# The Chain helper that links an engine's dependent instructions through one semaphore

A Trainium2 kernel in raw Bass, reviewed for correctness before it was run.

## The reference

~~~python
import math
import jax, jax.numpy as jnp
from jax import lax
import numpy as np
D_MODEL = 1024
BATCH = 1
SEQ = 1024
DEPTH = 2
DEC_BATCH = 8
DEC_SEQ = 16
PAST_LEN = 256
CHUNK = 64
Q_BLOCK = 128
HEAD_DIM = 64
FOX_HEADS = 4
FOX_DIM = FOX_HEADS * HEAD_DIM
FORGET_BIAS_INIT = 3.0
MLA_HEADS = 8
MLA_NOPE = 64
MLA_ROPE = 32
MLA_V = 64
MLA_Q_RANK = 256
MLA_KV_RANK = 128
MLA_DIM = MLA_HEADS * MLA_V
ROPE_THETA = 10000.0
SWA_HEADS = 4
SWA_KV_HEADS = 2
SWA_DIM = SWA_HEADS * HEAD_DIM
WINDOW = 128
WINDOW_CHUNKS = WINDOW // CHUNK
REL_BUCKETS = 32
REL_MAX_DIST = 128
D_MIX = FOX_DIM + MLA_DIM + SWA_DIM
D_FF = 4 * D_MODEL
SPLIT_SIZES = (FOX_DIM, FOX_DIM, FOX_DIM, FOX_HEADS,
               MLA_Q_RANK, MLA_KV_RANK, MLA_ROPE,
               SWA_DIM, SWA_KV_HEADS * HEAD_DIM, SWA_KV_HEADS * HEAD_DIM)
D_IN = sum(SPLIT_SIZES)
NEG_INF = -1e30
EPS = 1e-6
kernel_name = 'hybrid_fox_mla_swa_stream_step'
def _rmsnorm(x, g):
    x32 = x.astype(jnp.float32)
    y = x32 * lax.rsqrt(jnp.mean(x32 * x32, axis=-1, keepdims=True) + EPS)
    return (y * g.astype(jnp.float32)).astype(x.dtype)
def _rope(x, pos):
    d = x.shape[-1]
    half = d // 2
    inv = ROPE_THETA ** (-2.0 * jnp.arange(half, dtype=jnp.float32) / d)
    ang = pos.astype(jnp.float32)[:, None] * inv[None, :]
    cos, sin = jnp.cos(ang)[:, None, :], jnp.sin(ang)[:, None, :]
    x1, x2 = x[..., :half].astype(jnp.float32), x[..., half:].astype(jnp.float32)
    return jnp.concatenate([x1 * cos - x2 * sin, x1 * sin + x2 * cos], axis=-1).astype(x.dtype)
def _t5_bias(rel, table):
    nb = REL_BUCKETS // 2
    max_exact = nb // 2
    n = jnp.abs(rel)
    n_f = jnp.maximum(n, 1).astype(jnp.float32)
    large = max_exact + (jnp.log(n_f / max_exact) / math.log(REL_MAX_DIST / max_exact)
                         * (nb - max_exact)).astype(jnp.int32)
    large = jnp.minimum(large, nb - 1)
    bucket = jnp.where(rel > 0, nb, 0) + jnp.where(n < max_exact, n, large)
    return jnp.moveaxis(jnp.take(table, bucket, axis=0), -1, 0).astype(jnp.float32)
def _split_cols(z):
    points = []
    acc = 0
    for size in SPLIT_SIZES[:-1]:
        acc += size
        points.append(acc)
    return jnp.split(z, points, axis=-1)
def _mixer_inputs(h, pos, w_in, b_forget, g_q_a, w_uq, g_kv_a):
    b, s, _ = h.shape
    z = jnp.einsum('bsd,de->bse', h, w_in)
    fq, fk, fv, ff, cq, ckv, kr, sq, sk, sv = _split_cols(z)
    logf = jax.nn.log_sigmoid((ff + b_forget).astype(jnp.float32))
    q = jnp.einsum('bsr,re->bse', _rmsnorm(cq, g_q_a), w_uq).reshape(b, s, MLA_HEADS, MLA_NOPE + MLA_ROPE)
    mq = jnp.concatenate([q[..., :MLA_NOPE], _rope(q[..., MLA_NOPE:], pos)], axis=-1)
    ckv_n = _rmsnorm(ckv, g_kv_a)
    kpe = _rope(kr[:, :, None, :], pos)[:, :, 0, :]
    return (fq.reshape(b, s, FOX_HEADS, HEAD_DIM), fk.reshape(b, s, FOX_HEADS, HEAD_DIM),
            fv.reshape(b, s, FOX_HEADS, HEAD_DIM), logf, mq, ckv_n, kpe,
            sq.reshape(b, s, SWA_HEADS, HEAD_DIM), sk.reshape(b, s, SWA_KV_HEADS, HEAD_DIM),
            sv.reshape(b, s, SWA_KV_HEADS, HEAD_DIM))
def _mla_kv(ckv, kpe, w_ukv):
    b, s, _ = ckv.shape
    kv = jnp.einsum('bsr,re->bse', ckv, w_ukv).reshape(b, s, MLA_HEADS, MLA_NOPE + MLA_V)
    k = jnp.concatenate([kv[..., :MLA_NOPE],
                         jnp.broadcast_to(kpe[:, :, None, :], (b, s, MLA_HEADS, MLA_ROPE)).astype(kv.dtype)],
                        axis=-1)
    return k, kv[..., MLA_NOPE:]
def _attend(q, k, v, pos_q, pos_k, frame_causal, cum_q=None, cum_k=None):
    scale = q.shape[-1] ** -0.5
    logits = jnp.einsum('bqhd,bkhd->bhqk', q, k).astype(jnp.float32) * scale
    if cum_q is not None:
        logits = logits + cum_q[..., :, None] - cum_k[..., None, :]
    if frame_causal:
        mask = pos_k[None, :] <= pos_q[:, None]
    else:
        mask = (pos_k[None, :] // CHUNK) <= (pos_q[:, None] // CHUNK)
    p = jax.nn.softmax(jnp.where(mask, logits, NEG_INF), axis=-1)
    return jnp.einsum('bhqk,bkhd->bqhd', p.astype(v.dtype), v)
def _sweep(q, k, v, frame_causal, cum=None):
    b, s = q.shape[0], q.shape[1]
    pos = jnp.arange(s, dtype=jnp.int32)
    cum_t = None if cum is None else cum.transpose(0, 2, 1)
    def block(i):
        start = i * Q_BLOCK
        qb = lax.dynamic_slice_in_dim(q, start, Q_BLOCK, axis=1)
        pq = start + jnp.arange(Q_BLOCK, dtype=jnp.int32)
        cq = None if cum_t is None else lax.dynamic_slice_in_dim(cum_t, start, Q_BLOCK, axis=2)
        return _attend(qb, k, v, pq, pos, frame_causal, cq, cum_t)
    out = lax.map(block, jnp.arange(s // Q_BLOCK, dtype=jnp.int32))
    return jnp.moveaxis(out, 0, 1).reshape(b, s, -1)
def _sink_attend(q, k, v, bias, mask, sinks):
    b, n, tq, h, d = q.shape
    g = h // SWA_KV_HEADS
    qg = q.reshape(b, n, tq, SWA_KV_HEADS, g, d)
    logits = jnp.einsum('bnqkgd,bnskd->bnkgqs', qg, k).astype(jnp.float32) * d ** -0.5
    logits = logits + bias.reshape(SWA_KV_HEADS, g, tq, -1)
    logits = jnp.where(mask[:, None, None], logits, NEG_INF)
    sink = jnp.broadcast_to(sinks.reshape(SWA_KV_HEADS, g)[:, :, None, None].astype(jnp.float32),
                            logits.shape[:-1] + (1,))
    p = jax.nn.softmax(jnp.concatenate([logits, sink], axis=-1), axis=-1)[..., :-1]
    out = jnp.einsum('bnkgqs,bnskd->bnqkgd', p.astype(v.dtype), v)
    return out.reshape(b, n * tq, h * d)
def _swa_prompt(q, k, v, rel_table, sinks):
    b, s, h, d = q.shape
    nc = s // CHUNK
    pad = WINDOW_CHUNKS * CHUNK
    band_len = (WINDOW_CHUNKS + 1) * CHUNK
    def band(t):
        tp = jnp.pad(t, ((0, 0), (pad, 0), (0, 0), (0, 0))).reshape(b, nc + WINDOW_CHUNKS, CHUNK, SWA_KV_HEADS, d)
        return jnp.concatenate([tp[:, j:j + nc] for j in range(WINDOW_CHUNKS + 1)], axis=2)
    kb, vb = band(k), band(v)
    i = jnp.arange(CHUNK, dtype=jnp.int32)
    j = jnp.arange(band_len, dtype=jnp.int32)
    bias = _t5_bias((j[None, :] - pad) - i[:, None], rel_table)
    kpos = jnp.arange(nc, dtype=jnp.int32)[:, None] * CHUNK + j[None, :] - pad
    mask = jnp.broadcast_to((kpos >= 0)[:, None, :], (nc, CHUNK, band_len))
    return _sink_attend(q.reshape(b, nc, CHUNK, h, d), kb, vb, bias, mask, sinks)
def _swa_sample(q, k_new, v_new, cache_k, cache_v, pos_q, rel_table, sinks):
    w = cache_k.shape[1]
    k = jnp.concatenate([cache_k, k_new], axis=1)[:, None]
    v = jnp.concatenate([cache_v, v_new], axis=1)[:, None]
    pos_k = jnp.concatenate([pos_q[0] - w + jnp.arange(w, dtype=jnp.int32), pos_q])
    bias = _t5_bias(pos_k[None, :] - pos_q[:, None], rel_table)
    qc, kc = pos_q // CHUNK, pos_k // CHUNK
    mask = (kc[None, :] <= qc[:, None]) & (kc[None, :] >= qc[:, None] - WINDOW_CHUNKS)
    return _sink_attend(q[:, None], k, v, bias, mask[None], sinks)
def _merge(o_a, o_b, o_c, w_out):
    flat = lambda o: o.reshape(o.shape[0], o.shape[1], -1)
    return jnp.einsum('bse,ed->bsd', jnp.concatenate([flat(o_a), flat(o_b), flat(o_c)], axis=-1), w_out)
def _mlp(h, w_up, w_down):
    a = jnp.square(jax.nn.relu(jnp.einsum('bsd,df->bsf', h, w_up)))
    return jnp.einsum('bsf,fd->bsd', a, w_down)
def setup_inputs(seed: int = 0) -> dict:
    key = jax.random.key(seed)
    ks = jax.random.split(key, 23)
    nrm = lambda k, shape, scale=1.0: scale * jax.random.normal(k, shape, jnp.float32)
    swa_len = min(WINDOW, PAST_LEN)
    return {
        'x_prompt': nrm(ks[0], (BATCH, SEQ, D_MODEL)),
        'x_sample': nrm(ks[1], (DEC_BATCH, DEC_SEQ, D_MODEL)),
        'cache_fox_k': nrm(ks[2], (DEPTH, DEC_BATCH, PAST_LEN, FOX_HEADS, HEAD_DIM)),
        'cache_fox_v': nrm(ks[3], (DEPTH, DEC_BATCH, PAST_LEN, FOX_HEADS, HEAD_DIM)),
        'cache_fox_logf': jax.nn.log_sigmoid(FORGET_BIAS_INIT + nrm(ks[4], (DEPTH, DEC_BATCH, PAST_LEN, FOX_HEADS))),
        'cache_mla_ckv': nrm(ks[5], (DEPTH, DEC_BATCH, PAST_LEN, MLA_KV_RANK)),
        'cache_mla_krope': nrm(ks[6], (DEPTH, DEC_BATCH, PAST_LEN, MLA_ROPE)),
        'cache_swa_k': nrm(ks[7], (DEPTH, DEC_BATCH, swa_len, SWA_KV_HEADS, HEAD_DIM)),
        'cache_swa_v': nrm(ks[8], (DEPTH, DEC_BATCH, swa_len, SWA_KV_HEADS, HEAD_DIM)),
        'w_in': nrm(ks[9], (DEPTH, D_MODEL, D_IN), D_MODEL ** -0.5),
        'b_forget': FORGET_BIAS_INIT + nrm(ks[10], (DEPTH, FOX_HEADS), 0.5),
        'g_q_a': 1.0 + nrm(ks[11], (DEPTH, MLA_Q_RANK), 0.05),
        'w_uq': nrm(ks[12], (DEPTH, MLA_Q_RANK, MLA_HEADS * (MLA_NOPE + MLA_ROPE)), MLA_Q_RANK ** -0.5),
        'g_kv_a': 1.0 + nrm(ks[13], (DEPTH, MLA_KV_RANK), 0.05),
        'w_ukv': nrm(ks[14], (DEPTH, MLA_KV_RANK, MLA_HEADS * (MLA_NOPE + MLA_V)), MLA_KV_RANK ** -0.5),
        'swa_sinks': nrm(ks[15], (DEPTH, SWA_HEADS), 0.5),
        'w_out': nrm(ks[16], (DEPTH, D_MIX, D_MODEL), D_MIX ** -0.5),
        'g_attn': 1.0 + nrm(ks[17], (DEPTH, D_MODEL), 0.05),
        'g_mlp': 1.0 + nrm(ks[18], (DEPTH, D_MODEL), 0.05),
        'w_up': nrm(ks[19], (DEPTH, D_MODEL, D_FF), D_MODEL ** -0.5),
        'w_down': nrm(ks[20], (DEPTH, D_FF, D_MODEL), D_FF ** -0.5),
        'rel_bias': nrm(ks[21], (REL_BUCKETS, SWA_HEADS), 0.5),
        'g_final': 1.0 + nrm(ks[22], (D_MODEL,), 0.05),
    }
def reference(x_prompt, x_sample, cache_fox_k, cache_fox_v, cache_fox_logf, cache_mla_ckv,
              cache_mla_krope, cache_swa_k, cache_swa_v, w_in, b_forget, g_q_a, w_uq, g_kv_a,
              w_ukv, swa_sinks, w_out, g_attn, g_mlp, w_up, w_down, rel_bias, g_final):
    seq = x_prompt.shape[1]
    t_new = x_sample.shape[1]
    past = cache_fox_k.shape[2]
    w_keep = min(WINDOW, seq)
    pos_p = jnp.arange(seq, dtype=jnp.int32)
    pos_s = past + jnp.arange(t_new, dtype=jnp.int32)
    pos_all = jnp.arange(past + t_new, dtype=jnp.int32)
    xp, xs = x_prompt, x_sample
    st_p = [[] for _ in range(7)]
    st_s = [[] for _ in range(7)]
    for l in range(DEPTH):
        proj = (w_in[l], b_forget[l], g_q_a[l], w_uq[l], g_kv_a[l])
        fq, fk, fv, flf, mq, mckv, mkpe, sq, sk, sv = _mixer_inputs(_rmsnorm(xp, g_attn[l]), pos_p, *proj)
        o_a = _sweep(fq, fk, fv, True, jnp.cumsum(flf, axis=1))
        mk, mv = _mla_kv(mckv, mkpe, w_ukv[l])
        o_b = _sweep(mq, mk, mv, False)
        o_c = _swa_prompt(sq, sk, sv, rel_bias, swa_sinks[l])
        xp = xp + _merge(o_a, o_b, o_c, w_out[l])
        xp = xp + _mlp(_rmsnorm(xp, g_mlp[l]), w_up[l], w_down[l])
        for lst, arr in zip(st_p, (fk, fv, flf, mckv, mkpe, sk[:, seq - w_keep:], sv[:, seq - w_keep:])):
            lst.append(arr)
        fq, fk, fv, flf, mq, mckv, mkpe, sq, sk, sv = _mixer_inputs(_rmsnorm(xs, g_attn[l]), pos_s, *proj)
        cum = jnp.cumsum(jnp.concatenate([cache_fox_logf[l].astype(jnp.float32), flf], axis=1), axis=1)
        cum = cum.transpose(0, 2, 1)
        o_a = _attend(fq, jnp.concatenate([cache_fox_k[l], fk], axis=1),
                      jnp.concatenate([cache_fox_v[l], fv], axis=1),
                      pos_s, pos_all, True, cum[:, :, past:], cum)
        mk, mv = _mla_kv(jnp.concatenate([cache_mla_ckv[l], mckv], axis=1),
                         jnp.concatenate([cache_mla_krope[l], mkpe], axis=1), w_ukv[l])
        o_b = _attend(mq, mk, mv, pos_s, pos_all, False)
        o_c = _swa_sample(sq, sk, sv, cache_swa_k[l], cache_swa_v[l], pos_s, rel_bias, swa_sinks[l])
        xs = xs + _merge(o_a, o_b, o_c, w_out[l])
        xs = xs + _mlp(_rmsnorm(xs, g_mlp[l]), w_up[l], w_down[l])
        for lst, arr in zip(st_s, (fk, fv, flf, mckv, mkpe, sk, sv)):
            lst.append(arr)
    y_prompt = _rmsnorm(xp, g_final)
    y_sample = _rmsnorm(xs, g_final)
    sp = [jnp.stack(lst) for lst in st_p]
    ss = [jnp.stack(lst) for lst in st_s]
    return (y_prompt, y_sample, sp[0], sp[1], sp[2], sp[3], sp[4], sp[5], sp[6],
            ss[0], ss[1], ss[2], ss[3], ss[4], ss[5], ss[6])
_drawn_inputs = setup_inputs
def setup_inputs(seed=0):
    import zlib
    import numpy as np
    out = dict(_drawn_inputs(seed))
    spreads = {}
    factors = {'g_q_a': 8.0, 'swa_sinks': 38.98}
    for name, (base, spread) in spreads.items():
        noise = np.random.default_rng([zlib.crc32(name.encode()), seed]).standard_normal(out[name].shape)
        drawn = base * np.exp(spread * noise) if base else spread * noise
        out[name] = __import__('jax').numpy.asarray(drawn.astype(out[name].dtype))
    for name, factor in factors.items():
        out[name] = (out[name] * factor).astype(out[name].dtype)
    return out
~~~

## The kernel before

This version passed the check below.

Parts that the change does not touch are left out, as marked.

~~~python
from contextlib import ExitStack
import concourse.bass as bass
from concourse import mybir
ALU = mybir.AluOpType
ACT = mybir.ActivationFunctionType
AX_X = mybir.AxisListType.X
F32 = mybir.dt.float32
F32R = mybir.dt.float32r
BF16 = mybir.dt.bfloat16
P = 128
D = 1024
DEPTH = 2
NPT = 8
NT = NPT + 1
TOK = NT * P
KC = D // P
STREAMS, NEW = 8, 16
HD = 64
FOX_H, MLA_H, SWA_H = 4, 8, 4
ROPE, QR, KVR = 32, 256, 128
QK_M = HD + ROPE
FF = 4 * D
NEG = -1e30
EPS = 1e-6
SLABS_IN = [(0, 512), (512, 260), (772, 416), (1188, 512)]
D_IN = 1700
FSLAB = 512
NSLAB = FF // FSLAB
TOKG = 384
NG = TOK // TOKG
PC_IN = 4 * len(SLABS_IN)
PC_OUT = 8
PC_SLAB = 8
PC = PC_IN + PC_OUT + PC_SLAB * NSLAB
NSLOT = 6
UNITS = []
for _t in range(NPT):
    UNITS += [("q1", _t, 0), ("fox", _t, 0), ("fox", _t, 1), ("q2", _t, 0), ("fox", _t, 2), ("fox", _t, 3)]
    UNITS += [("swa", _t, h) for h in range(SWA_H)] + [("mla", _t, h) for h in range(MLA_H)]
UNITS += [("q1", NPT, 0), ("q2", NPT, 0)]
LAG = 2
def is_attn(u):
    return UNITS[u][0] in ("fox", "swa", "mla")
def key_blocks(u):
    kind, t, _ = UNITS[u]
    return list(range(max(0, t - 1), t + 1)) if kind == "swa" else list(range(t + 1))
ATTN, CHUNK0 = {}, {}
_chunks = 0
for _u in range(len(UNITS)):
    if is_attn(_u):
        ATTN[_u] = len(ATTN)
        CHUNK0[_u] = _chunks
        _chunks += (len(key_blocks(_u)) + 3) // 4
NATTN, NCHUNK = len(ATTN), _chunks
ACT_CHAIN, DVE_CHAIN, POOL_CHAIN = 1, 348, 2 * NT + 1
UNIT_OF = {a: u for u, a in ATTN.items()}
assert NCHUNK % 2 == 0
def chunks_of(u):
    blocks = key_blocks(u)
    return [(CHUNK0[u] + i, blocks[4 * i:4 * i + 4]) for i in range((len(blocks) + 3) // 4)]
ITEMS = [("fox", p) for p in range(4)] + [("swa", p) for p in range(4)] + [("mla", s) for s in range(STREAMS)]
NI = len(ITEMS)
SCALE64 = HD ** -0.5
SCALE_M = QK_M ** -0.5
class Signal:
    def __init__(self, sem, per_layer, before=0):
        self.sem, self.per_layer, self.before = sem, per_layer, before
    def at(self, layer, k):
        return layer * self.per_layer + (k + self.before)
class Chain:
    def __init__(self, eng, signal, layer):
        self.eng, self.signal, self.layer, self.k = eng, signal, layer, 0
    def link(self, ins):
        self.k += 1
        ins.then_inc(self.signal.sem, 1)
        self.eng.wait_ge(self.signal.sem, self.signal.at(self.layer, self.k))
    def close(self):
        assert self.k == self.signal.per_layer, (self.signal.sem, self.k)
def hybrid_step(nc, a, c, o):
    (y_p, y_s, fk_p, fv_p, lf_p, ckv_p, kr_p, sk_p, sv_p, fk_s, fv_s, lf_s, ckv_s, kr_s, sk_s, sv_s) = o
    with ExitStack() as ctx:
        first = 16512
        def at(name, offset, shape, dt=F32):
            return nc.alloc_sbuf_tensor_at(name, shape, dt, offset=first + offset)
        RING = 0
        RAW = RING + NSLOT * 8192
        HT = RAW + 2 * 4096
        Z = HT + 2 * KC * TOK * 4
        PERSIST = Z + 76800
        END = 229344 - first
        w_hi = [at(f"w_hi{i}", RING + i * 8192, [P, 1024], F32R) for i in range(NSLOT)]
        w_lo = [at(f"w_lo{i}", RING + i * 8192 + 4096, [P, 1024], F32R) for i in range(NSLOT)]
        raw = [at(f"w_raw{i}", RAW + i * 4096, [P, 1024]) for i in range(2)]
        hT_hi = at("hT_hi", HT, [P, KC, TOK], F32R)
        hT_lo = at("hT_lo", HT + KC * TOK * 4, [P, KC, TOK], F32R)
        top = [PERSIST]
        def keep(name, shape, dt=F32):
            n = 2 if dt == BF16 else 4
            for s in shape[1:]:
                n *= s
            t = at(name, top[0], shape, dt)
            top[0] += (n + 31) // 32 * 32
            assert top[0] <= END, (top[0], END)
            return t
        identF = keep("identF", [P, P])
        identB = keep("identB", [P, P], BF16)
        cmaskB = keep("cmaskB", [P, P], BF16)
        mmaskB = keep("mmaskB", [P, P], BF16)
        msq = keep("msq", [P, NT])
        rstd = keep("rstd", [P, NT])
        lat_ms = keep("lat_ms", [P, NT, 2])
        lat_rs = keep("lat_rs", [P, NT, 2])
        mhalf = keep("mhalf", [P, 2 * NT])
        one = keep("one", [P, 1])
        epsc = keep("epsc", [P, 2 * NT])
        b_bc = keep("b_bc", [P, FOX_H])
        sink_bc = keep("sink_bc", [P, SWA_H])
        sink_rows = keep("sink_rows", [P, 1])
        mx = keep("mx", [P, 4])
        negm = keep("negm", [P, 4])
        den = keep("den", [P, 4])
        es = keep("es", [P, 4])
        rinv = keep("rinv", [P, 4])
        ffz = keep("ffz", [P, NT, FOX_H])
        ff_t = keep("ff_t", [P, NT, FOX_H])
        ff_l = keep("ff_l", [P, NT, FOX_H])
        logf = keep("logf", [P, NT, FOX_H])
        NRM = Z + 41472
        LATT = NRM + 20480
        qkTf = at("qkTf", Z, [P, 4, TOK])
        Vf = at("Vf", Z + 18432, [P, NT, 256])
        qkTs = at("qkTs", Z + 27648, [P, 3, TOK])
        xin = [at(f"xin{i}", NRM + i * 4096, [P, D]) for i in range(2)]
        hbuf = [at(f"hbuf{i}", NRM + 8192 + i * 4096, [P, D]) for i in range(2)]
        g1_bc = at("g1_bc", NRM + 16384, [P, D])
        zc = at("zc", NRM, [P, NT, 416])
        Vs = at("Vs", NRM + 14976, [P, NT, 128])
        stg = [at(f"stg{i}", LATT + i * 2048, [P, 512]) for i in range(2)]
        latT = at("latT", LATT, [P, 3, TOK])
        mixTs = at("mixTs", LATT, [P, KC, P])
        qpeS = at("qpeS", LATT + 4096, [P, STREAMS, MLA_H, NEW])
        x = at("x", Z, [P, NT, D])
        aT_hi = at("aT_hi", Z + 36864, [P, 4, TOK], F32R)
        aT_lo = at("aT_lo", Z + 36864 + 18432, [P, 4, TOK], F32R)
        rbuf = [at(f"rbuf{i}", Z + 73728 + i * 1536, [P, TOKG]) for i in range(2)]
        mixin = [at(f"mixin{i}", Z + 36864 + i * 4096, [P, D]) for i in range(2)]
        h2buf = [at(f"h2buf{i}", Z + 45056 + i * 4096, [P, D]) for i in range(2)]
        g2_bc = at("g2_bc", Z + 53248, [P, D])
        kTm = at("kTm", HT, [QK_M, MLA_H, NPT * P])
        Vm = at("Vm", HT + 32768, [P, NPT, 512])
        nb8 = at("nb8", HT + 49152, [P, FOX_H, NPT * P])
        bias8 = at("bias8", HT + 65536, [P, SWA_H, 256])
        cs = at("cs", HT + 69632, [P, NT, 2, 16])
        kpeTs = at("kpeTs", HT + 70784, [P, P])
        pbuf = [at(f"pbuf{i}", RING + i * 4096, [P, NPT * P]) for i in range(3)]
        lb = [at(f"lb{i}", RING + i * 2048, [P, FOX_H, P]) for i in range(2)]
        krt = at("krt", RING + 8192, [P, 2, NT, 16])
        ptb = [at(f"ptb{i}", RING + 12288 + i * 2048, [P, 512]) for i in range(2)]
        qtok = at("qtok", RING + 16384, [P, MLA_H, QK_M])
        ropet = at("ropet", RING + 19456, [P, 2, MLA_H, 16])
        wukv = at("wukv", RING + 20480, [P, MLA_H, 2, HD])
        qTm = [at(f"qTm{i}", RING + 24576 + i * 4096, [QK_M, MLA_H, P]) for i in range(2)]
        omix = [at(f"omix{i}", RING + 32768 + i * 4096, [P, D]) for i in range(2)]
        wuq = at("wuq", RING + 40960, [P, 2, MLA_H * QK_M])
        gq_bc = at("gq_bc", RING + 47104, [P, QR])
        gkv_bc = at("gkv_bc", RING + 48128, [P, KVR])
        triL = at("triL", RING + 48640, [P, P])
        fk_c = at("fk_c", HT, [P, STREAMS, 2, 256])
        fv_c = at("fv_c", HT + 16384, [P, STREAMS, 2, 256])
        ckv_c = at("ckv_c", HT + 32768, [P, STREAMS, 2, KVR])
        kr_c = at("kr_c", HT + 40960, [P, STREAMS, 2, ROPE])
        sk_c = at("sk_c", HT + 43008, [P, STREAMS, 128])
        sv_c = at("sv_c", HT + 47104, [P, STREAMS, 128])
        tabS = at("tabS", HT + 51200, [P, 4, 256])
        triU = at("triU", HT + 55296, [P, 384])
        triN = at("triN", HT + 56832, [P, P])
        lf_c = at("lf_c", HT + 57344, [P, STREAMS, 2, FOX_H])
        maskF_f = at("maskF_f", HT + 57600, [P, 4, P])
        winM_f = at("winM_f", HT + 59648, [P, 240])
        maskF = at("maskF", HT + 60608, [P, 4, P], BF16)
        winM = at("winM", HT + 61632, [P, 240], BF16)
        lb8 = at("lb8", HT + 62112, [P, FOX_H, NEW])
        lbs = at("lbs", HT + 62368, [P, STREAMS, 2, FOX_H, NEW])
        qbdf = at("qbdf", RING + 12288, [P, 2, STREAMS, FOX_H, NEW])
        qlat = at("qlat", RING + 16384, [P, STREAMS, MLA_H, NEW])
        kcT = [at(f"kcT{i}", RING + (28672, 40960)[i], [P, 1024]) for i in range(2)]
        wukT = at("wukT", RING + 32768, [HD, MLA_H, P])
        olT = at("olT", RING + 32768, [P, MLA_H, STREAMS, NEW])
        qbds = at("qbds", RING + 36864, [P, STREAMS, SWA_H, NEW])
        pts = [at(f"pts{i}", RING + (38912, 45056)[i], [P, 3, P]) for i in range(2)]
        ps = ctx.enter_context(nc.psum_tensor("ps", [P, 8 * 512], F32))
        def bank(i, n=1):
            return ps[:, i * 512:(i + n) * 512]
        constA = at("constA", Z, [P, P])
        constB = at("constB", Z + 512, [P, P])
        onehot = at("onehot", Z + 1024, [32, 384])
        band = at("band", Z + 2560, [P, 256])
        relb = at("relb", Z + 3584, [32, SWA_H])
        relbb = at("relbb", Z + 3616, [32, SWA_H, P])
        skew = at("skew", Z + 5664, [P, SWA_H, 384])
        bias_t = at("bias_t", Z + 11808, [P, SWA_H, 256])
        bias_rows = at("bias_rows", Z + 15904, [P, 144])
        tab_t = at("tab_t", Z + 16480, [P, 4, 256])
        lat_junk = at("lat_junk", RING + 24576, [P, NT, QR + KVR])
        xs_d = nc.dram_tensor("residual_scratch", [NT, P, D], F32).ap()
        mix_d = nc.dram_tensor("mixer_scratch", [NPT, P, D], F32).ap()
        skew_h = nc.dram_tensor("bias_skew_scratch", [P, SWA_H, 384], F32)
        bias_d = nc.dram_tensor("bias_prompt_scratch", [P, SWA_H, 256], F32).ap()
        tabS_d = nc.dram_tensor("bias_stream_scratch", [P, 4, 256], F32).ap()
        def signal(name, per_layer, before=0):
            return Signal(ctx.enter_context(nc.semaphore(name)), per_layer, before)
        const_in = signal("const_in", 0)
        pro = signal("prologue_steps", 0)
        pro_pe = signal("prologue_pe", 0)
        pro_dve = signal("prologue_dve", 0)
        pro_dve2 = signal("prologue_dve_memset", 0)
        pro_pool = signal("prologue_pool", 0)
        skew_out = signal("skew_out", 0)
        raw_in = [signal(f"w_raw_in{i}", 16 * PC // 2) for i in range(2)]
        hi_done = signal("w_hi_done", PC)
        lo_done = signal("w_lo_done", PC, before=2)
        xin_in = [signal(f"xin_in{i}", 16 * n) for i, n in enumerate((5, 4))]
        g1_in = signal("g1_in", 16)
        ss1, rs1, h1, tp1, hi1, lo1 = [signal(n, NT) for n in
                                       ("msq1_done", "rstd1_done", "h1_done", "h1_transposed", "hT1_hi", "hT1_lo")]
        z_mm = signal("z_products", 36)
        z_ev = signal("z_evacuated", 36)
        stg_tp = signal("stg_transposed", 18)
        stg_ev = signal("stg_transposed_copied", 18)
        stg_out = [signal(f"stg_out{i}", 16 * n) for i, n in enumerate((6, 5))]
        prep_in = signal("prep_in", 16 * 17)
        prep_out = signal("prep_out", 16 * 10)
        latss = signal("lat_msq_done", 18)
        latrs = signal("lat_rstd_done", 1)
        lat_ok = signal("lat_normalised", NT)
        kr_ok = signal("kr_rotated", 1)
        lf_neg = signal("forget_neg_abs", 1)
        lf_ln = signal("forget_ln", 1)
        lf_ok = signal("logf_done", 1)
        lat_tp = signal("lat_transposed", NT)
        lat_ev = signal("lat_copied", NT)
        kpe_ev = signal("kpe_copied", NT)
        lb_ok = signal("lb_done", NPT)
        nb_mm = signal("nb_product", NPT)
        nb_ok = signal("nb_done", NPT)
        kv_mm = signal("kv_product", 24)
        kv_dve = signal("kv_copied_dve", 12)
        kv_act = signal("kv_copied_act", 12)
        sc_mm = signal("scores_ready", len(UNITS))
        sm_done = signal("probs_ready", len(UNITS))
        max_done = signal("max_done", NATTN)
        has_waited = signal("dve_has_waited", 0)
        rope_ok = signal("q_rotated", NT)
        pt_mm = signal("probs_transposed", NCHUNK)
        pt_dve = signal("probsT_copied_dve", NCHUNK // 2)
        pt_act = signal("probsT_copied_act", NCHUNK // 2)
        pv_mm = signal("values_product", NCHUNK)
        o_ev = signal("head_out_done", NATTN)
        mix_out = [signal(f"mix_out{i}", 16 * NPT // 2) for i in range(2)]
        cache_in = signal("cache_in", 16 * (11 + STREAMS))
        st_prep = signal("stream_tables_dve", 1)
        st_act = signal("stream_tables_act", 1)
        wk_mm = signal("wuk_transposed", 1)
        wk_ev = signal("wuk_copied", 1)
        ql_mm = signal("q_latent_product", 1)
        ql_ev = signal("q_latent_copied", 1)
        skt_mm = signal("cache_keys_transposed", NI)
        skt_ev = signal("cache_keysT_copied", NI)
        ssc = signal("stream_scores_ready", NI)
        smax = signal("stream_max_done", NI)
        sexp = signal("stream_probs_ready", NI)
        snorm = signal("stream_probs_normalised", NI)
        spt = signal("stream_probs_transposed", NI)
        spt_ev = signal("stream_probsT_copied", NI)
        spv = signal("stream_values_product", NI)
        acc_ev = signal("stream_out_copied", 3)
        ol_mm = signal("stream_latent_out_product", 1)
        mixs_ok = signal("stream_mix_done", 1)
# ... lines 279 to 309 left out
        TURN = [("d", 0), ("d", 1), ("u", 2), ("d", 2), ("d", 3), ("u", 3), ("u_next", 0), ("u_next", 1)]
# ... lines 311 to 331 left out
        def _(sp):
# ... lines 333 to 353 left out
            with sp.Fori(0, DEPTH) as l:
# ... lines 355 to 425 left out
                for i in range(2):
                    sp.wait_ge(mix_out[i].sem, mix_out[i].at(l, 16 * NPT // 2))
                    sp.wait_ge(stg_out[i].sem, stg_out[i].at(l, stg_out[i].per_layer))
                load(mixin[0][:], mix_d[0], mixin_in[0])
                load(mixin[1][:], mix_d[1], mixin_in[1])
# ... lines 431 to 463 left out
            for i in range(2):
                sp.wait_ge(stg_out[i].sem, stg_out[i].at(DEPTH - 1, stg_out[i].per_layer))
        @block.gpsimd
        def _(pool):
# ... lines 468 to 515 left out
        def _(act):
# ... lines 517 to 524 left out
            with act.Fori(0, DEPTH) as l:
# ... lines 526 to 603 left out
                for i in range(2):
                    act.wait_ge(stg_out[i].sem, stg_out[i].at(l, stg_out[i].per_layer))
                for t in range(NT):
                    for e, (c0, w) in enumerate(((0, QR), (QR, KVR))):
# ... lines 608 to 622 left out
                for i in range(len(UNITS) + LAG):
# ... lines 624 to 631 left out
                    if i < len(UNITS):
                        kind, t, h = UNITS[i]
                        S = bank(2 * (i % 2), 2)
# ... lines 635 to 642 left out
                        else:
# ... lines 644 to 650 left out
                            nc.scalar.activation(probs, S[:, 0:w] if kind == "mla" else probs, ACT.Exp,
                                                 bias=negm[:, c4], scale=SCALE_M if kind == "mla" else 1.0,
                                                 accum_out=den[:, c4]).then_inc(sm_done.sem, 1)
                act.wait_ge(cache_in.sem, cache_in.at(l, cache_in.per_layer))
                nc.scalar.copy(maskF[:], maskF_f[:])
                nc.scalar.copy(winM[:], winM_f[:]).then_inc(st_act.sem, 1)
# ... lines 657 to 764 left out
        def _(dve):
# ... lines 766 to 779 left out
            with dve.Fori(0, DEPTH) as l:
# ... lines 781 to 810 left out
                dve.wait_ge(z_ev.sem, z_ev.at(l, 36))
                dve.wait_ge(prep_in.sem, prep_in.at(l, prep_in.per_layer))
                b4 = b_bc[:].unsqueeze(1).broadcast_to([P, NT, FOX_H])
                chain.link(nc.vector.tensor_tensor(ff_t[:], ffz[:], b4, ALU.add))
# ... lines 815 to 860 left out
                for i in range(len(UNITS) + LAG):
# ... lines 862 to 869 left out
                    if i < len(UNITS):
                        kind, t, h = UNITS[i]
                        S = bank(2 * (i % 2), 2)
# ... lines 873 to 900 left out
                    if i >= LAG and is_attn(i - LAG):
# ... lines 902 to 913 left out
                        nc.vector.tensor_scalar(omix[t % 2][:, c0:c0 + HD], bank(6 + n % 2)[:, 0:HD], rinv[:, c4],
                                                None, ALU.mult).then_inc(o_ev.sem, 1)
                dve.wait_ge(cache_in.sem, cache_in.at(l, cache_in.per_layer))
                dve.wait_ge(sm_done.sem, sm_done.at(l, len(UNITS)))
                for i in range(2):
# ... lines 919 to 942 left out
                for i in range(NI + 3):
# ... lines 944 to 954 left out
                    if 1 <= i <= NI:
# ... lines 956 to 961 left out
                        S = bank(2 + n % 2)
# ... lines 963 to 1024 left out
        def _(pe):
# ... lines 1026 to 1038 left out
            with pe.Fori(0, DEPTH) as l:
# ... lines 1040 to 1088 left out
                stg_transposes(2 * NT - 1)
                pe.wait_ge(prep_in.sem, prep_in.at(l, prep_in.per_layer))
                pe.wait_ge(kr_ok.sem, kr_ok.at(l, 1))
                for t in range(NT):
# ... lines 1093 to 1123 left out
                def scores(u):
                    kind, t, h = UNITS[u]
                    S = bank(2 * (u % 2), 2)
# ... lines 1127 to 1207 left out
                last.then_inc(ql_mm.sem, 1)
                pe.wait_ge(cache_in.sem, cache_in.at(l, cache_in.per_layer))
                def cache_transposes(i):
                    kind, p = ITEMS[i]
# ... lines 1212 to 1230 left out
                def stream_scores(i):
                    kind, p = ITEMS[i]
                    kc = kcT[i % 2]
                    S = bank(2 + i % 2)
# ... lines 1235 to 1375 left out
_INS = ["x_prompt", "x_sample", "cache_fox_k", "cache_fox_v", "cache_fox_logf", "cache_mla_ckv", "cache_mla_krope",
        "cache_swa_k", "cache_swa_v", "w_in", "b_forget", "g_q_a", "w_uq", "g_kv_a", "w_ukv", "swa_sinks", "w_out",
        "g_attn", "g_mlp", "w_up", "w_down", "rel_bias", "g_final"]
_OUTS = [(1, 1024, 1024), (8, 16, 1024),
# ... lines 1380 to 1413 left out
def kernel(**inputs):
# ... lines 1415 to 1417 left out
    nc = _bacc.Bacc("TRN2", target_bir_lowering=False, num_devices=1)
    arrays, ins, consts = {}, {}, {}
    for name in _INS:
        arr = _np.ascontiguousarray(inputs[name])
        arrays[f"in_{name}_dram"] = arr
        ins[name] = nc.dram_tensor(f"in_{name}_dram", arr.shape, mybir.dt.from_np(arr.dtype), kind="ExternalInput").ap()
    for name, arr in shape_constants().items():
        arr = _np.ascontiguousarray(arr)
        arrays[f"const_{name}_dram"] = arr
        consts[name] = nc.dram_tensor(f"const_{name}_dram", arr.shape, mybir.dt.from_np(arr.dtype),
                                      kind="ExternalInput").ap()
    outs = [nc.dram_tensor(f"out_{i}_dram", shape, F32, kind="ExternalOutput").ap() for i, shape in enumerate(_OUTS)]
    hybrid_step(nc, ins, consts, outs)
    r = _run(nc, [arrays], core_ids=[0])
    return tuple(r.results[0][f"out_{i}_dram"] for i in range(len(_OUTS)))
~~~

## The change

The helper class `Chain` makes each linked instruction raise a step semaphore and makes the same engine wait for that step before it issues the next one. The edit names the helper's counter `steps`, so that it is not confused with the local function `signal(...)` that creates every semaphore in `hybrid_step`. The instruction stream and the semaphore counts are meant to stay the same.

~~~diff
--- before.py
+++ after.py
@@ -67,16 +67,16 @@
         self.sem, self.per_layer, self.before = sem, per_layer, before
     def at(self, layer, k):
         return layer * self.per_layer + (k + self.before)
 class Chain:
-    def __init__(self, eng, signal, layer):
-        self.eng, self.signal, self.layer, self.k = eng, signal, layer, 0
+    def __init__(self, eng, steps, layer):
+        self.eng, self.steps, self.layer, self.k = eng, steps, layer, 0
     def link(self, ins):
         self.k += 1
-        ins.then_inc(self.signal.sem, 1)
-        self.eng.wait_ge(self.signal.sem, self.signal.at(self.layer, self.k))
+        ins.then_inc(self.steps.sem, 1)
+        self.eng.wait_ge(self.steps.sem, self.steps.at(self.layer, self.k))
     def close(self):
-        assert self.k == self.signal.per_layer, (self.signal.sem, self.k)
+        assert self.k == self.steps.per_layer, (self.steps.sem, self.k)
 def hybrid_step(nc, a, c, o):
     (y_p, y_s, fk_p, fv_p, lf_p, ckv_p, kr_p, sk_p, sv_p, fk_s, fv_s, lf_s, ckv_s, kr_s, sk_s, sv_s) = o
     with ExitStack() as ctx:
         first = 16512
~~~

## The check

The check is the build for the chip, then a run in the instruction-level simulator with its race detector on. The run must end, and the outputs must be finite and agree with the reference within bounds. The ways it can end:

A. it passes
B. a data race: two accesses to the same memory (SBUF, PSUM or DRAM) that nothing orders, a PSUM bank conflict among them
C. a semaphore race: a wait that different increments can meet, or an increment or clear that is not ordered with a wait and can change what the wait sees
D. deadlock or hang: instructions wait on each other for ever, whether the build finds the cycle, the simulator stops, or the run times out
E. NaN or inf turns up in an output or on the way
F. wrong values: finite, but they differ from the reference by more than the check allows
G. a read of memory that was never written or still holds another tile's data, or an access out of bounds
H. the build refuses the kernel: no space, an operand or instruction that the hardware rules do not allow, or a check of the builder such as low-precision accumulation
I. the chip stops the program with an error

## The review, before the run

The diff is confined to `Chain`, a build-time Python class. What matters is whether any emitted instruction changes, or whether a reader of the old name remains.

**Inside the class.** The constructor assigns `self.eng, self.steps, self.layer, self.k = eng, steps, layer, 0`: four targets and four values, in the same order as before. `link` raises `self.k`, attaches `ins.then_inc(self.steps.sem, 1)`, then waits with `self.eng.wait_ge(self.steps.sem, self.steps.at(self.layer, self.k))`. `close` compares `self.k` with `self.steps.per_layer`, and its assertion message reads `self.steps.sem`. All five uses of the old attribute have moved, and none remains in the class.

**Name clashes.** `Chain` has no method called `steps` and no `__slots__`. The parameter is local to the constructor. The local function `signal` in `hybrid_step` was never visible inside the module-level class, so the rename neither uncovers nor hides anything.

**Counts.** `Signal.at` is untouched: `layer * self.per_layer + (k + self.before)`. With `DVE_CHAIN` = 348 and `before` = 0, link k waits for k in layer 0 and 348 + k in layer 1, ending at 696. Each link adds exactly 1. For `POOL_CHAIN` = 2 * 9 + 1 = 19 the thresholds run from 1 to 19, then 20 to 38. For `ACT_CHAIN` = 1 they are 1 and 2. Increment still precedes wait in `link`, so no engine waits for a step that it has not yet issued. `close` still checks the whole layer's count at build time.

**Same-engine ordering.** Some of the links exist because a Vector instruction can read stale data from the one before it without a semaphore, as the Trainium skill's VectorE page on DRAIN states. The wait sits in the same place on the same engine with the same value, so this protection is kept. The shown user, `chain.link(nc.vector.tensor_tensor(ff_t[:], ffz[:], b4, ALU.add))`, goes through `link` unchanged.

**Semaphore races.** The signal object handed to the constructor is the same one, so no semaphore is newly shared, cleared or created. No increment moves to another instruction. A wait that different increments can meet would have existed before as well.

**Memory.** SBUF offsets, overlays such as `kTm` over `hT_hi` and `pbuf` over the weight ring, PSUM bank selection through `bank(...)`, and the DRAM scratch tensors are untouched. Their orderings use signals outside `Chain`: `mix_out`, `stg_out`, `cache_in`, `sm_done`, `o_ev`. The large group waits, such as `prep_in.at(l, prep_in.per_layer)`, read `Signal.per_layer`, whose name did not change.

**Shapes, dtypes and numerics.** No operand, scale, mask or accumulation flag changes, so the values should be those of the version that passed.

**Place deserving the least trust.** The left-out lines hold the `Chain` constructions and perhaps other uses of its fields. A call written with the keyword `signal=...`, or an outside read of `chain.signal`, would raise a Python error while the program is being built, before any simulation. The shown code reaches the object only through `link`. The constructor takes three short arguments that are naturally passed by position, and a threshold needed elsewhere has its own `Signal` object. Nothing visible supports a leftover reader. Such a leftover could only be a build failure, never a silent change of ordering.

With the same instructions, increments and wait values, every other class of fault would have to come from the version that already passed.

Chances: A 96%, B 0.5%, C 0.5%, D 0.5%, E 0.2%, F 0.5%, G 0.2%, H 1.5%, I 0.1%.

Forecast: A

## The result

The version passed the check.

## Why

The edit renames one attribute and one constructor parameter of a Python helper that runs only while the program is built. Nothing in it changes a tile, an address, an operand or an engine.

**The riskiest place is the pairing inside `link`.** The increment is `ins.then_inc(self.steps.sem, 1)`, and the wait is `self.eng.wait_ge(self.steps.sem, self.steps.at(self.layer, self.k))`. Both read the same field, so they reach the same semaphore object, as they did under the old name. The increment is attached to the linked instruction, and the wait follows it in the same engine's stream.

**The threshold comes from unchanged code.** `Signal.at` still returns `layer * self.per_layer + (k + self.before)`, and `self.k += 1` still runs once per link. A chain of 348 links with no offset would wait for 1 to 348 in the first layer and 349 to 696 in the second. Each link raises the semaphore by 1.

**The per-layer total is still guarded.** `assert self.k == self.steps.per_layer` in `close` compares the link count with the amount that `at` adds per layer. Where `close` is called, a chain that is one link short fails the build.

**The constructor keeps its order.** `self.eng, self.steps, self.layer, self.k = eng, steps, layer, 0` pairs four targets with four values. The second position still holds the signal object, so positional calls keep their meaning.

**Leftover readers of the old name.** The construction calls stand in the lines left out. The check includes the build, and the build ran to the end. A call with `signal=` or a read of `chain.signal` on any path the build executes would have raised a Python error there. The pass therefore rules out such a reader on those paths.

**Slips that would have broken it (not run):**
- A missed rename in `link`, or in the condition that `close` asserts, would raise an attribute error at build time where that method is called. One in the assertion's message would show itself when the assertion failed, because Python evaluates the message at that point.
- An increment left on one signal and a wait moved to another could leave the engine waiting for a count that never arrives.
- Swapping `steps` and `layer` in the constructor's value list would put the layer where the signal belongs, and `.sem` would fail on it.
- A dropped `wait_ge` could leave consecutive dependent instructions on one engine unordered, which the race detector is there to find.

The version before the change passed the same check, and so did this one. That is what an unchanged instruction stream predicts.

The evidence does not include a comparison of the two emitted programs, so their identity is read from the diff rather than measured. The two passes also do not show that every link is needed.

## On a chip

A simulator pass does not show how this kernel runs on trn2, and no chip run is shown. The Trainium skill's VectorE page reports that on trn2 a same-engine read straight after a write can be stale without a semaphore, and by the code each link still puts that wait between the two.

## The review in hindsight

The forecast was right. The deciding step was checking that every reader moved with the assignment: "All five uses of the old attribute have moved, and none remains in the class." The five reads are one in the increment, two in the wait and two in `close`. From there the argument that the same semaphore receives the same increments and waits follows directly.

The review also placed the remaining doubt where it belonged. It named a construction with `signal=...` or an outside read of `chain.signal`, and said that either would stop the build before any simulation.

One statement went further than the text it rested on. "With `DVE_CHAIN` = 348 and `before` = 0" takes the offset as known, yet no printed line after its definition uses `DVE_CHAIN` or shows which signal a chain is given; what is visible is the default `before=0` in `Signal` and in `signal(...)`. The forecast does not depend on it, because the rename leaves any offset as it was.

## What to carry to other kernels

When a change renames a field of a synchronisation helper, count the reads of the old name and check that the increment and the wait still take their semaphore from the same field. Check that the constructor's targets and values still line up by position, and look for keyword calls and for outside reads or writes of the old name. Check also that the emitted instructions, increments, waits and thresholds are the same as in the version that passed, and look for a build-time Python error. The earlier pass is evidence about that check, not about a chip.
